# A change to a kernel

A Trainium2 kernel in raw Bass. Each change is traced through the code before it is run; then its result is given, and at the end why.

## The inputs

From the reference program:

~~~python
D_MODEL = 1024
BATCH = 1
SEQ = 512
DEPTH = 1
DEC_BATCH = 1
DEC_SEQ = 512
PAST_LEN = 128
RET_HEADS = 4
RET_DK = 128
RET_DV = 256
RET_CHUNK = 128
ATT_GROUPS = ((128, 1), (512, 4), (2048, 16))
ATT_HEADS_PER_GROUP = 8
ATT_HEADS = ATT_HEADS_PER_GROUP * len(ATT_GROUPS)
ATT_DH = 64
N_EXPERTS = 16
EC_CAPACITY_FACTOR = 2
EXPERT_HIDDEN = 2048
ROPE_THETA = 10000.0
EPS = 1e-6
N_BRANCHES = 2
RQ = RET_HEADS * RET_DK
RV = RET_HEADS * RET_DV
AQ = ATT_HEADS * ATT_DH
A_OUT = ATT_HEADS_PER_GROUP * ATT_DH
IN_COLS = 2 * RQ + 2 * RV + 3 * AQ + N_BRANCHES * D_MODEL
kernel_name = "hybrid_retention_dilated_attn_ec_moe_encoder"
_drawn_inputs = setup_inputs
def setup_inputs(seed: int = 0) -> dict:
    key = jax.random.key(seed)
    ks = jax.random.split(key, 20)
    f32 = jnp.float32
    def nrm(k, shape, scale):
        return jax.random.normal(k, shape, f32) * scale
    base_decay = jnp.log(1.0 - 2.0 ** (-5.0 - jnp.arange(RET_HEADS, dtype=f32)))
    return {
        "x_prompt": nrm(ks[0], (BATCH, SEQ, D_MODEL), 1.0),
        "x_sample": nrm(ks[1], (DEC_BATCH, DEC_SEQ, D_MODEL), 1.0),
        "norm_mix": 1.0 + nrm(ks[2], (DEPTH, D_MODEL), 0.02),
        "w_in": nrm(ks[3], (DEPTH, D_MODEL, IN_COLS), D_MODEL ** -0.5),
        "ret_log_decay_fwd": base_decay[None] * jnp.exp(nrm(ks[4], (DEPTH, RET_HEADS), 0.1)),
        "ret_log_decay_bwd": base_decay[None] * jnp.exp(nrm(ks[5], (DEPTH, RET_HEADS), 0.1)),
        "ret_norm": 1.0 + nrm(ks[6], (DEPTH, RV), 0.02),
        "w_ret_out": nrm(ks[7], (DEPTH, RV, D_MODEL), RV ** -0.5),
        "w_att_out": nrm(ks[8], (DEPTH, A_OUT, D_MODEL), A_OUT ** -0.5),
        "w_out": nrm(ks[9], (DEPTH, D_MODEL, D_MODEL), D_MODEL ** -0.5),
        "norm_ffn": 1.0 + nrm(ks[10], (DEPTH, D_MODEL), 0.02),
        "w_router": nrm(ks[11], (DEPTH, D_MODEL, N_EXPERTS), D_MODEL ** -0.5),
        "w_exp_gate": nrm(ks[12], (DEPTH, N_EXPERTS, D_MODEL, EXPERT_HIDDEN), D_MODEL ** -0.5),
        "w_exp_up": nrm(ks[13], (DEPTH, N_EXPERTS, D_MODEL, EXPERT_HIDDEN), D_MODEL ** -0.5),
        "w_exp_down": nrm(ks[14], (DEPTH, N_EXPERTS, EXPERT_HIDDEN, D_MODEL), EXPERT_HIDDEN ** -0.5),
        "norm_final": 1.0 + nrm(ks[15], (D_MODEL,), 0.02),
    }
def setup_inputs(seed=0):
    import zlib
    import numpy as np
    out = dict(_drawn_inputs(seed))
    spreads = {}
    factors = {'norm_mix': 3.18, 'ret_norm': 4.974, 'norm_ffn': 3.349, 'norm_final': 2.857}
    for name, (base, spread) in spreads.items():
        noise = np.random.default_rng([zlib.crc32(name.encode()), seed]).standard_normal(out[name].shape)
        drawn = base * np.exp(spread * noise) if base else spread * noise
        out[name] = __import__('jax').numpy.asarray(drawn.astype(out[name].dtype))
    for name, factor in factors.items():
        out[name] = (out[name] * factor).astype(out[name].dtype)
    return out
~~~

## The kernel

This version passes the check below. Parts that the changes do not touch are left out, as marked.

~~~python
from contextlib import ExitStack, contextmanager
import numpy as np
import concourse.bass as bass
from concourse import mybir
F32 = mybir.dt.float32
F32R = mybir.dt.float32r
BF16 = mybir.dt.bfloat16
F16 = mybir.dt.float16
U32 = mybir.dt.uint32
ALU = mybir.AluOpType
ACT = mybir.ActivationFunctionType
AXX = mybir.AxisListType.X
P = 128
D = 1024
KC = D // P
T = 512
NB = 2
NT = T // P
RH, RDK, RDV = 4, 128, 256
NG, HG, DH = 3, 8, 64
HP = HG // 2
NE, FH = 16, 2048
CAP = 2 * T // NE
RES = 4
WIN0 = 64
EPS = 1e-6
MASKED = -1.0e30
NA, NBC, NC = 256, 384, 256
UNIT = KC * NBC
HEADS_LOOP = RH - 1
PIECES = ((0, 3), (3, 6), (6, 8))
PER_HEAD = {"w": 6, "piece": 18, "proj": 24, "tr": 34, "sc": 20, "out": 6, "turn": 16, "rope": 16, "ret": 1,
            "score": 8, "step": 8, "link": 11}
PER_COL = {"w": 4, "piece": 4, "proj": 16, "mix": 4}
PER_BATCH = {"w": 44, "piece": 94, "proj": 176, "tr": 164, "sc": 80, "out": 28, "turn": 64, "rope": 64, "ret": 4,
             "score": 32, "step": 32, "mix": 16, "f": 8, "hi": 28, "lo": 20, "link": 54}
MK = 2
MN = 1024
RAW_SLOTS, SPLIT_SLOTS = 6, 4
UNITS = NE * 24
START = 1
class Tally:
    def __init__(self, slots=1):
        self.slots, self.items, self.laps, self.k = slots, 0, 0, 0
    def n(self, more=0):
        return self.items + (self.k + more)
    @property
    def slot(self):
        return self.k % self.slots
    @property
    def lap(self):
        return self.laps + self.k // self.slots
@contextmanager
def rolled(eng, count, tallies, per):
    with eng.Fori(0, count) as i:
        kept = {}
        for name, t in tallies.items():
            step = per.get(name, 0)
            assert step % t.slots == 0, name
            kept[name] = (t.items, t.laps, t.k)
            if step:
                t.items = t.items + i * step
                t.laps = t.laps + i * (step // t.slots)
        yield i
        for name, t in tallies.items():
            items, laps, k = kept[name]
            assert t.k - k == per.get(name, 0), (name, t.k - k, per.get(name, 0))
            t.items, t.laps, t.k = items, laps, k + count * per.get(name, 0)
def head_schedule(att, proj):
    tiles = [(u, i) for u in (range(3) if proj else (3,)) for i in range(NT)]
    out, behind = [], []
    def project(n):
        for _ in range(n):
            if tiles:
                u, i = tiles.pop(0)
                out.append(("P", u, i))
                if i < len(PIECES):
                    out.append(("W", i))
                if behind:
                    out.append(behind.pop(0))
                if u == 0:
                    behind.append(("R", 0, i))
    steps = 2 * NT
    for s in range(steps + 1):
        if att and s == 0:
            project(1)
        if att and s < steps:
            out.append(("S", s))
        if proj or s % 3:
            project(1)
        if att and s == NT + 1:
            out.append(("V", 0))
        if att and s > 0:
            out.append(("T", s - 1))
        project(1 if proj and s % 3 == 0 and s > 0 else 0)
    project(12)
    out.extend(behind)
    if att:
        out.append(("V", 1))
    return out
def retention_schedule():
# ... lines 102 to 104 left out
    for n in range(NG * NT):
        g, i = divmod(n, NT)
        out.append(("P", g, i))
        if i < len(PIECES):
            out.append(("W", i))
        if n in extra:
            out.append(extra[n])
        if behind:
            out.append(behind.pop(0))
        behind.append(("R", g, i))
    out.extend(behind)
    return out
def hybrid_encoder(nc, x, w_a, w_b, w_c, w_ca, w_d, w_router, gains, decays, norm_final,
# ... lines 118 to 120 left out
    with ctx:
        base = 16512
        cursor = [base]
        def put(name, shape, dt, at=None):
            size = int(np.prod(shape[1:])) * {F32: 4, F32R: 4, U32: 4, BF16: 2, F16: 2}[dt]
            size = -(-size // 32) * 32
            place = cursor[0] if at is None else at
            if at is None:
                cursor[0] += size
            return nc.alloc_sbuf_tensor_at(name, shape, dt, offset=place), place, size
        ident, _, _ = put("ident", [P, P], F32)
        rope_r, _, _ = put("rope_r", [P, NT, 2, RDK // 2], F32)
        rope_a, _, _ = put("rope_a", [P, RES, 2, DH // 2], F32)
        mask0, _, _ = put("mask0", [P, 7 * P], BF16)
        mask12, _, _ = put("mask12", [P, 2 * P], BF16)
        dist, _, _ = put("dist", [P, 2, 7 * P], F16)
        gain, _, _ = put("gain", [P, 3, KC], F32)
        decay_all, _, _ = put("decay_all", [P, RH, 2], F32)
        router, _, _ = put("router", [P, KC, NE], F32)
        small, small_at, _ = put("small", [P, 64], F32)
        aff_t, _, _ = put("aff_t", [NE, NB * T], F32)
        decay_cur = small[:, 0:2]
        ms = small[:, 4:8]
# ... lines 144 to 158 left out
        h_lo, _, _ = put("h_lo", [P, KC, T], F32R)
        ret_t, ret_at, _ = put("ret_t", [P, KC, T], F32)
        att_t, att_at, _ = put("att_t", [P, HP, T], F32)
        w_at = cursor[0]
        w_raw = [put(f"w_raw{i}", [P, UNIT], F32)[0] for i in range(2)]
        w_hi = [put(f"w_hi{i}", [P, UNIT], F32R)[0] for i in range(2)]
        w_lo = [put(f"w_lo{i}", [P, UNIT], F32R)[0] for i in range(2)]
        xt, _, _ = put("xt", [P, NT, D], F32, at=ret_at)
        merged, _, _ = put("merged", [P, NT, D], F32, at=ret_at)
        area = cursor[0]
        decay, _, _ = put("decay", [P, 7 * P], F32)
        qk_t = [put(f"qk_t{g}", [P, 2, T], F32)[0] for g in range(NG)]
        v_a = [put(f"v_a{g}", [P, RES, P], F32)[0] for g in range(NG)]
        prob = [put(f"prob{i}", [P, 6 * P], F32)[0] for i in range(2)]
        prob_t, _, _ = put("prob_t", [P, RES + 2, T], F32)
        rqk_t, _, _ = put("rqk_t", [P, 2, T], F32)
        v_r, _, _ = put("v_r", [P, NT, RDV], F32)
        swish, _, _ = put("swish", [P, NT, RDV], F32)
        sd, _, _ = put("sd", [P, NT, T], F32)
        rot1 = [put(f"rot1_{i}", [P, 256], F32)[0] for i in range(2)]
        rot2 = [put(f"rot2_{i}", [P, 256], F32)[0] for i in range(2)]
        assert cursor[0] <= 229344, cursor[0]
        top_end = cursor[0]
        cursor[0] = area
        r_hi, _, _ = put("r_hi", [P, KC, T], F32R)
        r_lo, _, _ = put("r_lo", [P, KC, T], F32R)
        cursor[0] = area
        norm2, _, _ = put("norm2", [P, NT, D], F32)
        norm2_t, _, _ = put("norm2_t", [P, 2, KC, P], F32)
        aff, _, _ = put("aff", [P, NT, NE], F32)
        tmp = [put(f"tmp{i}", [P, T], F32)[0] for i in range(2)]
        aff_pad, _, _ = put("aff_pad", [48, T], F32)
        best, _, _ = put("best", [48, CAP], F32)
        best_at, _, _ = put("best_at", [48, CAP], U32)
        best_f, _, _ = put("best_f", [48, CAP], F32)
        assert cursor[0] <= area + 65536
        cursor[0] = area + 32768
        a_hi, _, _ = put("a_hi", [P, HP, T], F32R)
        a_lo, _, _ = put("a_lo", [P, HP, T], F32R)
        gate_s = [put(f"gate_s{i}", [P, NT, NC], F32)[0] for i in range(2)]
        assert cursor[0] <= 229344
        cursor[0] = w_at
        m_raw = [put(f"m_raw{i}", [P, MK, MN], F32)[0] for i in range(RAW_SLOTS)]
        y_tile, _, _ = put("y_tile", [P, NB * NT, D], F32, at=w_at)
        out_tile = [put(f"out_tile{i}", [P, D], F32)[0] for i in range(2)]
        m_gate, _, _ = put("m_gate", [P, NE], F32)
        m_index, _, _ = put("m_index", [P, NE], U32)
        gate_now, _, _ = put("gate_now", [P, 8], F32)
        index_get, _, _ = put("index_get", [P, 8], U32)
        index_add, _, _ = put("index_add", [P, 8], U32)
        final_gain, _, _ = put("final_gain", [P, D], F32)
        assert cursor[0] <= area
        cursor[0] = h_at
        m_hi = [put(f"m_hi{i}", [P, MK, MN], F32R)[0] for i in range(SPLIT_SLOTS)]
        m_lo = [put(f"m_lo{i}", [P, MK, MN], F32R)[0] for i in range(2)]
        hid_hi, _, _ = put("hid_hi", [P, KC, P], F32R)
        assert cursor[0] <= att_at + 8192
        cursor[0] = area + 36864
        m_lo += [put(f"m_lo{i}", [P, MK, MN], F32R)[0] for i in range(2, SPLIT_SLOTS)]
        hid_lo, _, _ = put("hid_lo", [P, KC, P], F32R)
        assert cursor[0] <= 229344
        cursor[0] = area
        xs, _, _ = put("xs", [P, D], F32)
        xs_hi, _, _ = put("xs_hi", [P, KC, P], F32R)
        xs_lo, _, _ = put("xs_lo", [P, KC, P], F32R)
        m_swish, _, _ = put("m_swish", [P, MN], F32)
        hid, _, _ = put("hid", [P, MN], F32)
        scaled, _, _ = put("scaled", [P, D], F32)
        m_tmp = [put(f"m_tmp{i}", [P, T], F32)[0] for i in range(2)]
        assert cursor[0] <= area + 36864
        bank = [ctx.enter_context(nc.psum_tensor(f"bank{i}", [P, 2, 512], F32)) for i in range(4)]
        ps_proj, ps_tr, ps_sc, ps_out = bank
        ps_g, ps_t, ps_u, ps_d = bank
        def sem(name):
            return ctx.enter_context(nc.semaphore(name))
        s_const = sem("consts_loaded")
        s_x = [sem(f"x_loaded{i}") for i in range(NT)]
        s_xr = [sem(f"x_reloaded{i}") for i in range(NT)]
        s_wraw = [sem(f"weights_loaded{i}") for i in range(2)]
        s_whi = sem("weights_hi")
        s_wlo = [sem(f"weights_lo{i}") for i in range(2)]
        s_proj = sem("tile_projected")
        s_proj_free = [sem(f"projection_read{i}") for i in range(2)]
        s_tr = sem("transposed")
        s_tr_free = [sem(f"transposed_read{i}") for i in range(2)]
        s_sc = sem("scores_done")
        s_sc_free = [sem(f"scores_read{i}") for i in range(2)]
        s_out = sem("outputs_done")
        s_out_free = [sem(f"outputs_read{i}") for i in range(2)]
        s_gated = sem("outputs_gated")
        s_link = sem("vector_step_done")
        s_ms = sem("mean_square_ready")
        s_var = sem("inverse_variance_ready")
        s_rstd = sem("rstd_ready")
        s_xn = sem("tile_normalised")
        s_hi = sem("operand_hi")
        s_lo = sem("operand_lo")
        s_rope_x = sem("rotation_products")
        s_rope = sem("rotated")
        s_dexp = sem("decay_exponents")
# ... lines 259 to 267 left out
        s_gate = sem("first_gate_ready")
        s_n2 = sem("router_tile_normalised")
        s_shift = sem("router_shift")
        s_aff = sem("affinities")
        s_store_x = sem("mixed_tokens_stored")
        s_store_n = sem("normalised_tokens_stored")
        s_batch_stored = sem("batch_stored")
        s_best = sem("best_tokens")
        s_route = sem("routes_ready")
        s_mraw = [sem(f"expert_weights_loaded{i}") for i in range(RAW_SLOTS)]
        s_mhi = sem("expert_weights_hi")
        s_mlo = sem("expert_weights_lo")
        s_used = sem("expert_weights_used")
        s_mtr = sem("expert_transposed")
# ... lines 282 to 291 left out
        s_added_seen = sem("expert_output_add_seen")
        s_y = [sem(f"result_loaded{i}") for i in range(NB * NT)]
        s_ysq = sem("result_mean_square")
        s_yvar = sem("result_inverse_variance")
# ... lines 296 to 299 left out
        n_const = 10
        primed = [*s_wlo, s_batch_stored, s_n2, s_proj, *s_tr_free, s_lo, *s_proj_free, s_out,
                  *s_out_free, *s_sc_free, s_sm, s_merged, s_scaled, s_added_seen]
        def apart(eng, spacer):
            eng.sem_inc(spacer, 1)
        def mixer_tallies():
            return {"w": Tally(2), "proj": Tally(2), "tr": Tally(2), "sc": Tally(2), "out": Tally(2),
                    "turn": Tally(2), "rope": Tally(2), "ret": Tally(), "score": Tally(2),
                    "step": Tally(2), "mix": Tally(), "f": Tally(2), "hi": Tally(), "lo": Tally(),
                    "link": Tally(), "piece": Tally()}
        def some(*names):
            return {k: v for k, v in mixer_tallies().items() if k in names}
        def all_read(eng, frees, t):
            eng.wait_ge(frees[0], START + t.lap + t.slot)
            eng.wait_ge(frees[1], START + t.lap)
        def residual_added(eng, proj, i):
            eng.wait_ge(s_proj_free[i % 2], START + proj.lap - 1 + i // 2)
        def thirds(a, groups):
            return a.rearrange("p (g h d) -> p g h d", g=groups, h=2)
        block = ctx.enter_context(nc.Block())
        @block.sync
        def _(sp):
            for dst, src in ((ident[:, :], ident_c), (rope_r[:, :, :, :], rope_r_c),
                             (rope_a[:, :, :, :], rope_a_c), (mask0[:, :], mask0_c),
                             (mask12[:, :], mask12_c), (dist[:, :, :], dist_c), (gain[:, :, :], gains),
                             (decay_all[:, :, :], decays), (router[:, :, :], w_router)):
                sp.dma_start(dst, src).then_inc(s_const, 16)
            t = {"w": Tally(2)}
            w = t["w"]
            def load_unit(src, size):
                sp.wait_ge(s_wlo[w.slot], START + w.lap)
                sp.dma_start(w_raw[w.slot][:, 0:size], src).then_inc(s_wraw[w.slot], 16)
                w.k += 1
            def load_head(h):
                for u in range(3):
                    load_unit(w_a[h, u], KC * NA)
                for u in range(3):
                    load_unit(w_b[h, u], KC * NBC)
            with rolled(sp, NB, t, PER_BATCH) as b:
                sp.wait_ge(s_batch_stored, START + b)
                sp.wait_ge(s_n2, START + b * NT)
                apart(sp, s_apart_sp)
                for i in range(NT):
                    sp.dma_start(xt[:, i, :], x[b, i]).then_inc(s_x[i], 16)
                load_head(0)
                with rolled(sp, HEADS_LOOP, t, {"w": 6}) as h:
                    load_head(h + 1)
                with rolled(sp, D // NC, t, {"w": 4}) as n:
                    for u in range(3):
                        load_unit(w_c[n, u], KC * NC)
                    load_unit(w_ca[n], HP * NC)
                for n in range(D // NC):
                    load_unit(w_d[n], KC * NC)
                    if n == 1:
                        sp.wait_ge(s_tr, b * PER_BATCH["tr"] + 152)
                        apart(sp, s_apart_sp)
                        for i in range(NT):
                            sp.dma_start(xt[:, i, :], x[b, i]).then_inc(s_xr[i], 16)
            sp.wait_ge(s_proj, START + NB * PER_BATCH["proj"])
            sp.dma_start(final_gain[:, :], norm_final).then_inc(s_const, 16)
            mt = {"raw": Tally(RAW_SLOTS), "unit": Tally()}
            def load_expert_unit(src):
                raw, unit = mt["raw"], mt["unit"]
                if unit.k >= RAW_SLOTS:
                    sp.wait_ge(s_mlo, unit.n(1 - RAW_SLOTS))
                    apart(sp, s_apart_sp)
                sp.dma_start(m_raw[raw.slot][:, :, :], src.rearrange("(c p) n -> p c n", p=P))\
                    .then_inc(s_mraw[raw.slot], 16)
                raw.k += 1
                unit.k += 1
            def load_in(weights, e, f):
                for j in range(4):
                    load_expert_unit(weights[e, MK * P * j:MK * P * (j + 1), MN * f:MN * (f + 1)])
            def load_down(e, f):
                for j in range(4):
                    row = MN * f + MK * P * j
                    load_expert_unit(w_down[e, row:row + MK * P, :])
            def load_expert(e, last):
                load_in(w_gate, e, 1)
                load_in(w_up, e, 1)
                load_down(e, 0)
                if not last:
                    load_in(w_gate, e + 1, 0)
                    load_in(w_up, e + 1, 0)
                load_down(e, 1)
            load_in(w_gate, 0, 0)
            load_in(w_up, 0, 0)
            with rolled(sp, NE - 1, mt, {"raw": 24, "unit": 24}) as e:
                load_expert(e, False)
            load_expert(NE - 1, True)
            sp.wait_ge(s_added, 16 * NE)
            sp.wait_ge(s_mlo, UNITS)
            for i in range(NB * NT):
                sp.dma_start(y_tile[:, i, :], y[P * i:P * (i + 1), :]).then_inc(s_y[i], 16)
            for i in range(NB * NT):
                sp.wait_ge(s_yout, i + 1)
                sp.dma_start(out[i // NT, i % NT], out_tile[i % 2][:, :]).then_inc(s_stored[i % 2], 16)
            for i in range(2):
                sp.wait_ge(s_stored[i], 16 * NB * NT // 2)
        @block.gpsimd
        def _(pool):
            for each in primed:
                pool.sem_inc(each, START)
            t = some("turn", "mix", "proj")
            turn, mix, proj = t["turn"], t["mix"], t["proj"]
            def add_rotation():
                pool.wait_ge(s_rope_x, turn.n(1))
                pool.tensor_tensor(rot1[turn.slot][:, :], rot1[turn.slot][:, :], rot2[turn.slot][:, :],
                                   ALU.add).then_inc(s_rope, 1)
                turn.k += 1
            def add_rotations():
                for _ in range(NT + NG * NT):
                    add_rotation()
                proj.k += PER_HEAD["proj"]
            with rolled(pool, NB, t, PER_BATCH) as b:
                add_rotations()
                with rolled(pool, HEADS_LOOP, t, {"turn": 16, "proj": 24}):
                    add_rotations()
                pool.wait_ge(s_lo, START + b * PER_BATCH["lo"] + 20)
                apart(pool, s_apart_pool)
                with rolled(pool, D // NC, t, {"mix": 4, "proj": 16}) as n:
                    proj.k += 3 * NT
                    for i in range(NT):
                        pool.wait_ge(s_proj_free[proj.slot], START + proj.lap + 1)
                        pool.tensor_tensor(merged[:, i, bass.ds(n * NC, NC)], gate_s[0][:, i, :],
                                           gate_s[1][:, i, :], ALU.add).then_inc(s_merged, 1)
                        mix.k += 1
                        proj.k += 1
                proj.k += NT * (D // NC)
                for i in range(NT):
                    residual_added(pool, proj, i)
                    apart(pool, s_apart_pool)
                    pool.dma_start(y[bass.ds(b * T + i * P, P), :], xt[:, i, :]).then_inc(s_store_x, 16)
                for i in range(NT):
                    pool.wait_ge(s_n2, START + b * NT + i + 1)
                    apart(pool, s_apart_pool)
                    pool.dma_start(normed[bass.ds(b * T + i * P, P), :], norm2[:, i, :])\
                        .then_inc(s_store_n, 16)
                pool.wait_ge(s_store_x, b * (16 * NT) + 16 * NT)
                pool.wait_ge(s_store_n, b * (16 * NT) + 16 * NT)
                pool.sem_inc(s_batch_stored, 1)
            pool.wait_ge(s_store_x, 16 * NB * NT)
            pool.wait_ge(s_route, 1)
            def expert(e, last):
                if not last:
                    pool.wait_ge(s_mtr, e * 6 + 2)
                    pool.wait_ge(s_gather, e * 16 + 16)
                    pool.tensor_copy(index_get[:, 0:1], m_index[:, bass.ds(e + 1, 1)])\
                        .then_inc(s_igot, 1)
                    pool.wait_ge(s_igot, e * 2 + 2)
                    apart(pool, s_apart_pool)
                    pool.indirect_dma_start(
                        out=xs[:, :], out_offset=None, in_=normed,
                        in_offset=bass.IndirectOffsetOnAxis(ap=index_get[:, 0:1], axis=0)
                    ).then_inc(s_gather, 16)
                pool.tensor_copy(index_add[:, 0:1], m_index[:, bass.ds(e, 1)]).then_inc(s_igot, 1)
                pool.wait_ge(s_igot, e * 2 + (3 if not last else 2))
                pool.wait_ge(s_scaled, START + e + 1)
                apart(pool, s_apart_pool)
                pool.indirect_dma_start(
                    out=y, out_offset=bass.IndirectOffsetOnAxis(ap=index_add[:, 0:1], axis=0),
                    in_=scaled[:, :], in_offset=None, compute_op=ALU.add
                ).then_inc(s_added, 16)
                pool.wait_ge(s_added, e * 16 + 16)
                pool.sem_inc(s_added_seen, 1)
            pool.tensor_copy(index_get[:, 0:1], m_index[:, 0:1]).then_inc(s_igot, 1)
            pool.wait_ge(s_igot, 1)
            pool.indirect_dma_start(
                out=xs[:, :], out_offset=None, in_=normed,
                in_offset=bass.IndirectOffsetOnAxis(ap=index_get[:, 0:1], axis=0)
            ).then_inc(s_gather, 16)
            with pool.Fori(0, NE - 1) as e:
                expert(e, False)
            expert(NE - 1, True)
        @block.tensor
        def _(pe):
            t = some("w", "proj", "tr", "sc", "out", "rope", "ret", "step")
            w, proj, tr, sc, outs = t["w"], t["proj"], t["tr"], t["sc"], t["out"]
            def project(cols, chunks, hi, lo, tokens):
                sl = w.slot
                wh = w_hi[sl][:, 0:chunks * cols].rearrange("p (c n) -> p c n", c=chunks)
                wl = w_lo[sl][:, 0:chunks * cols].rearrange("p (c n) -> p c n", c=chunks)
                pe.wait_ge(s_proj_free[proj.slot], START + proj.lap)
                for c in range(chunks):
                    for n, (a, v) in enumerate(((hi, wh), (hi, wl), (lo, wh))):
                        last = pe.matmul(ps_proj[:, proj.slot, 0:cols], a[:, c, tokens], v[:, c, :],
                                         start=c == n == 0, stop=c == chunks - 1 and n == 2)
                last.then_inc(s_proj, 1)
                proj.k += 1
            def unit_ready():
                pe.wait_ge(s_wlo[w.slot], START + w.lap + 1)
            def transposes(ins, rows=P, cols=P):
                pe.wait_ge(s_tr_free[tr.slot], START + tr.lap)
                for j, a in enumerate(ins):
                    last = pe.transpose(ps_tr[0:cols, tr.slot, rows * j:rows * (j + 1)], a,
                                        ident[0:rows, 0:rows])
                last.then_inc(s_tr, 1)
                tr.k += 1
            def natural(i):
                return slice(i * P, (i + 1) * P)
            def residue(i):
                return slice(i, T, RES)
# ... lines 502 to 585 left out
            pe.wait_ge(s_const, 16 * (n_const - 1))
            with rolled(pe, NB, t, PER_BATCH) as b:
                for i in range(NT):
                    pe.wait_ge(s_xn, b * NT + i + 1)
# ... lines 590 to 598 left out
                def columns(last):
                    for u in (1, 2, 3) if last else (1, 2, 3, 0):
                        unit_ready()
                        if u == 2:
                            pe.wait_ge(s_lo, START + b * PER_BATCH["lo"] + 20)
                        for i in range(NT):
                            if u < 3:
                                a, l = ((h_hi, h_lo), (h_hi, h_lo), (r_hi, r_lo))[u]
                                project(NC, KC, a, l, natural(i))
                            else:
                                project(NC, HP, a_hi, a_lo, natural(i))
                        w.k += 1
# ... lines 611 to 623 left out
                for i in range(NT):
                    pe.wait_ge(s_n2, START + b * NT + i + 1)
                    for half in range(2):
                        transposes([norm2[:, i, natural(4 * half + j)] for j in range(4)])
# ... lines 628 to 642 left out
            pe.wait_ge(s_route, 1)
            mt = {"unit": Tally(), "slot": Tally(SPLIT_SLOTS), "tr": Tally(), "step": Tally(), "op": Tally()}
            unit, slot, mtr, step, op = mt["unit"], mt["slot"], mt["tr"], mt["step"], mt["op"]
            def use(ps, hi, lo, chunk, first, last):
                pe.wait_ge(s_mlo, unit.n(1))
                wh, wl = m_hi[slot.slot], m_lo[slot.slot]
                for k in range(MK):
                    for n, (a, v) in enumerate(((hi, wh), (hi, wl), (lo, wh))):
                        for half in range(2):
                            mm = pe.matmul(ps[:, half, :], a[:, chunk + k, :],
                                           v[:, k, 512 * half:512 * (half + 1)],
                                           start=first and k == n == 0,
                                           stop=last and k == MK - 1 and n == 2)
                mm.then_inc(s_used, 1)
                unit.k += 1
                slot.k += 1
            def gate_cols():
                pe.wait_ge(s_sg, step.n())
                for j in range(4):
                    use(ps_g, xs_hi, xs_lo, MK * j, j == 0, j == 3)
            def up_cols():
                pe.wait_ge(s_hid, step.n())
                for j in range(4):
                    use(ps_u, xs_hi, xs_lo, MK * j, j == 0, j == 3)
                step.k += 1
            def expert_transposes(ins):
                for half in range(2):
                    if mtr.k >= 2:
                        pe.wait_ge(s_tlo, mtr.n(-1))
                    for j in range(4):
                        last = pe.transpose(ps_t[:, half, natural(j)], ins[:, natural(4 * half + j)],
                                            ident[:, :])
                    last.then_inc(s_mtr, 1)
                    mtr.k += 1
            def hidden_transposes(nth):
                pe.wait_ge(s_hid, nth)
                expert_transposes(hid)
            def token_transposes(nth):
                pe.wait_ge(s_gather, nth)
                expert_transposes(xs)
            def operand_ready():
                pe.wait_ge(s_tlo, mtr.n())
            def down(e, f):
                operand_ready()
                if f == 0:
                    pe.wait_ge(s_scaled, START + e)
                for j in range(4):
                    use(ps_d, hid_hi, hid_lo, MK * j, f == 0 and j == 0, f == 1 and j == 3)
            def expert(e, last):
                gate_cols()
                hidden_transposes(e * 2 + 1)
                up_cols()
                if not last:
                    token_transposes(e * 16 + 32)
                down(e, 0)
                if not last:
                    gate_cols()
                hidden_transposes(e * 2 + 2)
                if not last:
                    up_cols()
                down(e, 1)
# ... lines 704 to 706 left out
            up_cols()
            with rolled(pe, NE - 1, mt, {"unit": 24, "slot": 24, "tr": 6, "step": 2}) as e:
                expert(e, False)
            expert(NE - 1, True)
        @block.scalar
        def _(act):
            t = some("w", "proj", "tr", "sc", "out", "turn", "ret", "score", "mix", "hi")
            w, proj, tr, outs = t["w"], t["proj"], t["tr"], t["out"]
            def split_unit(size, part=None):
                lo, hi = (0, 8) if part is None else PIECES[part]
                cols = slice(size // 8 * lo, size // 8 * hi)
                act.wait_ge(s_wraw[w.slot], w.lap * 16 + 16)
                act.wait_ge(s_proj, START + w.items * NT + (NT * (w.k - 1) if w.k >= 2 else 0))
                act.activation(w_hi[w.slot][:, cols], w_raw[w.slot][:, cols], ACT.Copy)\
                    .then_inc(s_whi, 1)
                if hi == 8:
                    w.k += 1
            def operand_hi(dst, src, scale=1.0):
                act.activation(dst, src, ACT.Copy, scale=scale).then_inc(s_hi, 1)
                t["hi"].k += 1
            def run(schedule, kind, sizes):
                ret, score = t["ret"], t["score"]
                sizes = list(sizes)
                for what, *arg in schedule:
# ... lines 731 to 805 left out
                    elif what == "A":
                        tr.k += 1
                        if arg[0] == 1:
                            ret.k += 1
                assert not sizes
            act.wait_ge(s_const, 16 * (n_const - 1))
            with rolled(act, NB, t, PER_BATCH) as b:
                act.wait_ge(s_batch_stored, START + b)
                for i in range(NT):
# ... lines 815 to 838 left out
                def outputs_hi(chunks):
                    for c in chunks:
                        if c < KC:
                            operand_hi(r_hi[:, c, :], ret_t[:, c, :], gain[:, 2, c:c + 1])
                        else:
                            operand_hi(a_hi[:, c - KC, :], att_t[:, c - KC, :])
                def gate(u, i):
                    act.wait_ge(s_proj, START + proj.n(1))
                    act.activation(gate_s[u][:, i, :], ps_proj[:, proj.slot, 0:NC], ACT.Sigmoid)\
                        .then_inc(s_proj_free[proj.slot], 1)
# ... lines 849 to 897 left out
                tr.k += 3 * NT
            mt = {"raw": Tally(RAW_SLOTS), "slot": Tally(SPLIT_SLOTS), "unit": Tally(), "done": Tally(),
                  "tr": Tally(), "step": Tally()}
            raw, slot, unit, done, mtr, step = mt.values()
            def split_units():
                for _ in range(4):
                    act.wait_ge(s_mraw[raw.slot], raw.lap * 16 + 16)
                    if unit.k >= SPLIT_SLOTS:
                        act.wait_ge(s_used, unit.n(1 - SPLIT_SLOTS))
                    act.activation(m_hi[slot.slot][:, :, :], m_raw[raw.slot][:, :, :], ACT.Copy)\
                        .then_inc(s_mhi, 1)
                    for x in (raw, slot, unit):
                        x.k += 1
            def swish_step():
                act.wait_ge(s_used, done.n())
                act.wait_ge(s_hid, step.n())
                act.activation(m_swish[:, :], ps_g[:, :, :], ACT.Silu).then_inc(s_sg, 1)
                step.k += 1
            def hidden_hi():
                for half in range(2):
                    act.wait_ge(s_mtr, mtr.n(1))
                    act.activation(hid_hi[:, 4 * half:4 * half + 4, :], ps_t[:, half, :], ACT.Copy)\
                        .then_inc(s_thi, 1)
                    mtr.k += 1
            def tokens_hi(nth):
                for half in range(2):
                    act.wait_ge(s_mf, nth + half)
                    act.activation(xs_hi[:, 4 * half:4 * half + 4, :], m_tmp[half][:, :], ACT.Copy)\
                        .then_inc(s_thi, 1)
                    mtr.k += 1
            def after(units=4):
                done.k += units
            def expert(e, last):
                after()
                split_units()
                swish_step()
                hidden_hi()
                after()
                split_units()
                if not last:
                    tokens_hi(e * 2 + 3)
                after()
                split_units()
                if not last:
                    after()
                    split_units()
                    swish_step()
                hidden_hi()
                if not last:
                    after()
                    split_units()
                after()
                if not last:
                    split_units()
                act.activation(gate_now[:, 0:1], m_gate[:, bass.ds(e, 1)], ACT.Copy).then_inc(s_gnow, 1)
                act.wait_ge(s_gnow, e + 1)
                act.wait_ge(s_used, done.n())
                act.wait_ge(s_added_seen, START + e)
                act.activation(scaled[:, :], ps_d[:, :, :], ACT.Copy, scale=gate_now[:, 0:1])\
                    .then_inc(s_scaled, 1)
            split_units()
            act.wait_ge(s_route, 1)
            tokens_hi(1)
            after()
            split_units()
            swish_step()
            after()
            split_units()
            per = {"raw": 24, "slot": 24, "unit": 24, "done": 24, "tr": 6, "step": 2}
            with rolled(act, NE - 1, mt, per) as e:
                expert(e, False)
            expert(NE - 1, True)
            for i in range(NB * NT):
                act.wait_ge(s_y[i], 16)
                act.wait_ge(s_ysq, i)
# ... lines 973 to 977 left out
        def _(dve):
# ... lines 979 to 981 left out
            def then(ins):
                ins.then_inc(s_link, 1)
                link.k += 1
                dve.wait_ge(s_link, link.n())
            def split_unit(size, part=None):
                lo, hi = (0, 8) if part is None else PIECES[part]
                cols = slice(size // 8 * lo, size // 8 * hi)
                dve.wait_ge(s_whi, t["piece"].n(1))
                ins = dve.tensor_tensor(w_lo[w.slot][:, cols], w_raw[w.slot][:, cols],
                                        w_hi[w.slot][:, cols].bitcast(F32), ALU.subtract)
                t["piece"].k += 1
                if hi == 8:
                    ins.then_inc(s_wlo[w.slot], 1)
                    w.k += 1
            def inverse(dst, src, width):
                then(dve.tensor_scalar(dst, src, 1.0 / width, EPS, ALU.mult, ALU.add))
                return dve.reciprocal(dst, dst)
# ... lines 999 to 1012 left out
            def scale_step():
                i = t["step"].slot
                dve.wait_ge(s_exp, t["step"].n(1))
                then(dve.reciprocal(pinv[:, i:i + 1], psum_row[:, i:i + 1]))
                dve.tensor_scalar(prob[i][:, :], prob[i][:, :], pinv[:, i:i + 1], None, ALU.mult)\
                    .then_inc(s_prob, 1)
                t["step"].k += 1
# ... lines 1020 to 1125 left out
            def operand_lo(dst, src, hi, scale=None):
                dve.wait_ge(s_hi, t["hi"].n(1))
                if scale is None:
                    ins = dve.tensor_tensor(dst, src, hi.bitcast(F32), ALU.subtract)
                else:
                    ins = dve.scalar_tensor_tensor(dst, src, scale, hi.bitcast(F32), ALU.mult, ALU.subtract)
                t["hi"].k += 1
                return ins
            dve.wait_ge(s_const, 16 * (n_const - 1))
            with rolled(dve, NB, t, PER_BATCH) as b:
                dve.wait_ge(s_ms, b * (2 * NT) + NT)
                inverse(ms_inv, ms, D).then_inc(s_var, 1)
# ... lines 1138 to 1143 left out
                def gained(i, half, which, dst, slot):
                    dve.tensor_tensor(dst, ps_tr[:, slot, :].rearrange("p (c n) -> p c n", c=4),
                                      gain[:, which, 4 * half:4 * half + 4].unsqueeze(2)
                                      .to_broadcast([P, 4, P]), ALU.mult).then_inc(s_tr_free[slot], 1)
                def hidden_operand_lo(i, half):
                    operand_lo(h_lo[:, 4 * half:4 * half + 4, P * i:P * (i + 1)],
                               tmp[t["lo"].k % 2][:, :].rearrange("p (c n) -> p c n", c=4),
                               h_hi[:, 4 * half:4 * half + 4, P * i:P * (i + 1)]).then_inc(s_lo, 1)
                    t["lo"].k += 1
# ... lines 1153 to 1170 left out
                def outputs_lo(chunks):
                    for c in chunks:
                        if c < KC:
                            ins = operand_lo(r_lo[:, c, :], ret_t[:, c, :], r_hi[:, c, :], gain[:, 2, c:c + 1])
                        else:
                            ins = operand_lo(a_lo[:, c - KC, :], att_t[:, c - KC, :], a_hi[:, c - KC, :])
                        ins.then_inc(s_lo, 1)
                        t["lo"].k += 1
# ... lines 1179 to 1219 left out
                        dve.tensor_tensor(dst, ps_proj[:, proj.slot, 0:NC], dst, ALU.add)\
                            .then_inc(s_proj_free[proj.slot], 1)
                        proj.k += 1
                        if i == 1 and n < D // NC - 1:
                            split_unit(KC * NC)
                dve.wait_ge(s_ms, b * (2 * NT) + 2 * NT)
                inverse(ms_inv, ms, D).then_inc(s_var, 1)
                dve.wait_ge(s_rstd, b * 2 + 2)
                for i in range(NT):
                    dve.tensor_scalar(norm2[:, i, :], xt[:, i, :], rstd[:, i:i + 1], None, ALU.mult)\
                        .then_inc(s_n2, 1)
                for i in range(NT):
                    for half in range(2):
                        dve.wait_ge(s_tr, tr.n(1))
                        gained(i, half, 1, norm2_t[:, i % 2, 4 * half:4 * half + 4, :], tr.slot)
                        tr.k += 1
                    dve.wait_ge(s_out, START + outs.n(1))
                    then(dve.reduce_max(soft[:, i:i + 1], ps_out[:, outs.slot, 0:NE], AXX))
                    dve.tensor_scalar(soft[:, i:i + 1], soft[:, i:i + 1], -1.0, None, ALU.mult)\
                        .then_inc(s_shift, 1)
                    dve.wait_ge(s_out_free[outs.slot], START + outs.lap + 1)
                    outs.k += 1
                    then(dve.reciprocal(soft_inv[:, i:i + 1], soft_sum[:, i:i + 1]))
                    dve.tensor_scalar(aff[:, i, :], aff[:, i, :], soft_inv[:, i:i + 1], None, ALU.mult)\
                        .then_inc(s_aff, 1)
                for i in range(NT):
                    dve.wait_ge(s_tr, tr.n(1))
                    dve.tensor_copy(aff_t[:, bass.ds(b * T + i * P, P)], ps_tr[0:NE, tr.slot, 0:P])\
                        .then_inc(s_tr_free[tr.slot], 1)
                    tr.k += 1
            all_read(dve, s_tr_free, tr)
            then(dve.memset(aff_pad[:, :], 0.0))
            dve.tensor_copy(aff_pad[0:NE, :], aff_t[:, 0:T])
            then(dve.tensor_copy(aff_pad[32:32 + NE, :], aff_t[:, T:2 * T]))
            for r in range(CAP // 8):
                eight = slice(8 * r, 8 * r + 8)
                then(dve.max(best[:, eight], aff_pad[:, :]))
                then(dve.max_index(best_at[:, eight], best[:, eight], aff_pad[:, :]))
                then(dve.match_replace(aff_pad[:, :], best[:, eight], aff_pad[:, :], -1.0))
            dve.tensor_copy(best_f[:, :], best_at[:, :]).then_inc(s_best, 1)
            dve.wait_ge(s_tr, tr.n(1))
            dve.tensor_copy(m_gate[0:CAP, :], ps_tr[0:CAP, tr.slot, 0:NE])
            then(dve.tensor_copy(m_gate[CAP:2 * CAP, :], ps_tr[0:CAP, tr.slot, 32:32 + NE]))
            tr.k += 1
            dve.wait_ge(s_tr, tr.n(1))
            dve.tensor_copy(m_index[0:CAP, :], ps_tr[0:CAP, tr.slot, 0:NE])
            dve.tensor_scalar(m_index[CAP:2 * CAP, :], ps_tr[0:CAP, tr.slot, 32:32 + NE], float(T), None,
                              ALU.add).then_inc(s_route, 1)
            mt = {"raw": Tally(RAW_SLOTS), "slot": Tally(SPLIT_SLOTS), "unit": Tally(), "done": Tally(),
                  "tr": Tally(), "step": Tally()}
            raw, slot, unit, done, mtr, step = mt.values()
            def split_units():
                for _ in range(4):
                    dve.wait_ge(s_mhi, unit.n(1))
                    dve.tensor_tensor(m_lo[slot.slot][:, :, :], m_raw[raw.slot][:, :, :],
                                      m_hi[slot.slot][:, :, :].bitcast(F32), ALU.subtract)\
                        .then_inc(s_mlo, 1)
                    for x in (raw, slot, unit):
                        x.k += 1
            def hidden_step():
                dve.wait_ge(s_used, done.n())
                dve.wait_ge(s_sg, step.n(1))
                dve.wait_ge(s_mtr, mtr.n())
                dve.tensor_tensor(hid[:, :].rearrange("p (a n) -> p a n", a=2), ps_u[:, :, :],
                                  m_swish[:, :].rearrange("p (a n) -> p a n", a=2), ALU.mult)\
                    .then_inc(s_hid, 1)
                step.k += 1
            def part(a, half):
                return a[:, 4 * half:4 * half + 4, :]
            def hidden_lo():
                for half in range(2):
                    dve.wait_ge(s_thi, mtr.n(1))
                    dve.tensor_tensor(part(hid_lo, half), ps_t[:, half, :].rearrange("p (c n) -> p c n", c=4),
                                      part(hid_hi, half).bitcast(F32), ALU.subtract).then_inc(s_tlo, 1)
                    mtr.k += 1
            def tokens_lo():
                for half in range(2):
                    dve.wait_ge(s_mtr, mtr.n(half + 1))
                    dve.tensor_tensor(m_tmp[half][:, :].rearrange("p (c n) -> p c n", c=4),
                                      ps_t[:, half, :].rearrange("p (c n) -> p c n", c=4),
                                      gain[:, 1, 4 * half:4 * half + 4].unsqueeze(2)
                                      .to_broadcast([P, 4, P]), ALU.mult).then_inc(s_mf, 1)
                for half in range(2):
                    dve.wait_ge(s_thi, mtr.n(1))
                    dve.tensor_tensor(part(xs_lo, half), m_tmp[half][:, :].rearrange("p (c n) -> p c n", c=4),
                                      part(xs_hi, half).bitcast(F32), ALU.subtract).then_inc(s_tlo, 1)
                    mtr.k += 1
            def after():
                done.k += 4
            def expert(last):
                after()
                split_units()
                hidden_lo()
                after()
                split_units()
                hidden_step()
                if not last:
                    tokens_lo()
                after()
                split_units()
                if not last:
                    after()
                    split_units()
                hidden_lo()
                if not last:
                    after()
                    split_units()
                    hidden_step()
                after()
                if not last:
                    split_units()
            dve.wait_ge(s_store_x, 16 * NB * NT)
            split_units()
            tokens_lo()
            after()
            split_units()
            after()
            split_units()
            hidden_step()
            per = {"raw": 24, "slot": 24, "unit": 24, "done": 24, "tr": 6, "step": 2}
            with rolled(dve, NE - 1, mt, per):
                expert(False)
            expert(True)
            dve.wait_ge(s_ysq, NB * NT)
            then(dve.tensor_scalar(y_inv, y_ms, 1.0 / D, EPS, ALU.mult, ALU.add))
            dve.reciprocal(y_inv, y_inv).then_inc(s_yvar, 1)
            dve.wait_ge(s_yrstd, 1)
            dve.wait_ge(s_const, 16 * n_const)
            for i in range(NB * NT):
                if i >= 2:
                    dve.wait_ge(s_stored[i % 2], 16 * (i // 2))
                dve.scalar_tensor_tensor(out_tile[i % 2][:, :], y_tile[:, i, :], y_ms[:, i:i + 1],
                                         final_gain[:, :], ALU.mult, ALU.mult).then_inc(s_yout, 1)
def rope_tables():
    f = np.float32
    ret_inv = f(1.0) / np.power(f(10000.0), np.linspace(0.0, 1.0, RDK // 2, dtype=f))
    att_inv = np.power(10000.0, -np.arange(0, DH, 2) / DH).astype(f)
    p, r = np.arange(P)[:, None], np.arange(RES)[None, :]
    ret = ((p + P * r).astype(f)[..., None] * ret_inv).astype(np.float64)
    att = ((RES * p + r).astype(f)[..., None] * att_inv).astype(np.float64)
    return [np.stack([np.cos(a), np.sin(a)], axis=2).astype(f) for a in (ret, att)]
def masks():
    q, k = np.arange(P)[:, None, None], np.arange(P)[None, None, :]
    shift = np.arange(-(RES - 1), RES)[None, :, None]
    near = np.abs(RES * (k - q) + shift) <= WIN0
    first = np.where(near, 0.0, MASKED).reshape(P, 7 * P)
    gap = np.arange(P)[None, :] - np.arange(P)[:, None]
    second = np.where(np.concatenate([np.abs(gap) <= WIN0, gap % RES == 0], axis=1), 0.0, MASKED)
    return first.astype(mybir.dt.np(BF16)), second.astype(mybir.dt.np(BF16))
def distances():
    d = np.arange(7 * P)[None, :] - (NT - 1) * P - np.arange(P)[:, None]
    return np.stack([np.maximum(d, 0), np.maximum(-d, 0)], axis=1).astype(np.float16)
def units(w):
    n, rows, cols = w.shape
    return np.ascontiguousarray(w.reshape(n, rows // P, P, cols).transpose(0, 2, 1, 3).reshape(n, P, -1))
def kernel(**inputs):
# ... lines 1376 to 1383 left out
    def cols(m, at, n):
        return m[:, at:at + n]
# ... lines 1386 to 1399 left out
    final = np.ascontiguousarray(np.broadcast_to(a["norm_final"][None, :], (P, D)))
    x = np.concatenate([a["x_prompt"], a["x_sample"]]).reshape(NB, NT, P, D)
    rope_r, rope_a = rope_tables()
    mask0, mask12 = masks()
# ... lines 1404 to 1413 left out
    args = [nc.dram_tensor(n, v.shape, mybir.dt.from_np(v.dtype), kind="ExternalInput").ap()
            for n, v in ins.items()]
    normed = nc.dram_tensor("normed", (NB * T, D), F32, kind="Internal").ap()
    y = nc.dram_tensor("y", (NB * T, D), F32, kind="Internal").ap()
    out = nc.dram_tensor("out", (NB, NT, P, D), F32, kind="ExternalOutput").ap()
    hybrid_encoder(nc, *args, normed, y, out)
    r = run_bass_kernel_spmd(nc, [ins], core_ids=[0])
    got = np.asarray(r.results[0]["out"]).reshape(NB, T, D)
    return got[0:1], got[1:2]
~~~

## The check

Each version is built for the chip and then run in the instruction-level simulator with its race detector on. The run must end, and the outputs must be finite and agree with the reference within bounds. A version can fail by a data race, a semaphore race, a deadlock, NaN or inf, wrong values, a read of memory that it has not written, or a refusal by the build. The simulator fills memory that was never written with NaN and refuses most reads of bytes that still belong to an earlier tile.

## Change 1, to the kernel above

~~~diff
--- before.py
+++ after.py
@@ -36,7 +36,7 @@
              "score": 32, "step": 32, "mix": 16, "f": 8, "hi": 28, "lo": 20, "link": 54}
 MK = 2
 MN = 1024
-RAW_SLOTS, SPLIT_SLOTS = 6, 4
+RAW_SLOTS, SPLIT_SLOTS = 8, 4
 UNITS = NE * 24
 START = 1
 class Tally:
@@ -198,7 +198,7 @@
         gate_s = [put(f"gate_s{i}", [P, NT, NC], F32)[0] for i in range(2)]
         assert cursor[0] <= 229344
         cursor[0] = w_at
-        m_raw = [put(f"m_raw{i}", [P, MK, MN], F32)[0] for i in range(RAW_SLOTS)]
+        m_raw = [put(f"m_raw{i}", [P, MK, MN], F32)[0] for i in range(RAW_SLOTS - 1)]
         y_tile, _, _ = put("y_tile", [P, NB * NT, D], F32, at=w_at)
         out_tile = [put(f"out_tile{i}", [P, D], F32)[0] for i in range(2)]
         m_gate, _, _ = put("m_gate", [P, NE], F32)
@@ -210,12 +210,17 @@
         assert cursor[0] <= area
         cursor[0] = h_at
         m_hi = [put(f"m_hi{i}", [P, MK, MN], F32R)[0] for i in range(SPLIT_SLOTS)]
-        m_lo = [put(f"m_lo{i}", [P, MK, MN], F32R)[0] for i in range(2)]
+        assert cursor[0] <= ret_at
+        cursor[0] = ret_at
         hid_hi, _, _ = put("hid_hi", [P, KC, P], F32R)
-        assert cursor[0] <= att_at + 8192
+        hid_lo, _, _ = put("hid_lo", [P, KC, P], F32R)
+        m_raw.append(put(f"m_raw{RAW_SLOTS - 1}", [P, MK, MN], F32)[0])
+        assert cursor[0] <= att_at
+        cursor[0] = att_at
+        m_lo = [put("m_lo0", [P, MK, MN], F32R)[0]]
+        assert cursor[0] <= w_at
         cursor[0] = area + 36864
-        m_lo += [put(f"m_lo{i}", [P, MK, MN], F32R)[0] for i in range(2, SPLIT_SLOTS)]
-        hid_lo, _, _ = put("hid_lo", [P, KC, P], F32R)
+        m_lo += [put(f"m_lo{i}", [P, MK, MN], F32R)[0] for i in range(1, SPLIT_SLOTS)]
         assert cursor[0] <= 229344
         cursor[0] = area
         xs, _, _ = put("xs", [P, D], F32)
@@ -360,6 +365,8 @@
             mt = {"raw": Tally(RAW_SLOTS), "unit": Tally()}
             def load_expert_unit(src):
                 raw, unit = mt["raw"], mt["unit"]
+                if unit.k == RAW_SLOTS - 1:
+                    sp.wait_ge(s_store_x, 16 * NB * NT)
                 if unit.k >= RAW_SLOTS:
                     sp.wait_ge(s_mlo, unit.n(1 - RAW_SLOTS))
                     apart(sp, s_apart_sp)
@@ -438,6 +445,10 @@
                 pool.wait_ge(s_store_x, b * (16 * NT) + 16 * NT)
                 pool.wait_ge(s_store_n, b * (16 * NT) + 16 * NT)
                 pool.sem_inc(s_batch_stored, 1)
+            for i in range(SPLIT_SLOTS):
+                pool.wait_ge(s_mhi, i + 1)
+                pool.tensor_tensor(m_lo[i][:, :, :], m_raw[i][:, :, :], m_hi[i][:, :, :].bitcast(F32),
+                                   ALU.subtract).then_inc(s_mlo, 1)
             pool.wait_ge(s_store_x, 16 * NB * NT)
             pool.wait_ge(s_route, 1)
             def expert(e, last):
@@ -1257,6 +1268,7 @@
                 then(dve.max_index(best_at[:, eight], best[:, eight], aff_pad[:, :]))
                 then(dve.match_replace(aff_pad[:, :], best[:, eight], aff_pad[:, :], -1.0))
             dve.tensor_copy(best_f[:, :], best_at[:, :]).then_inc(s_best, 1)
+            dve.wait_ge(s_store_x, 16 * NB * NT)
             dve.wait_ge(s_tr, tr.n(1))
             dve.tensor_copy(m_gate[0:CAP, :], ps_tr[0:CAP, tr.slot, 0:NE])
             then(dve.tensor_copy(m_gate[CAP:2 * CAP, :], ps_tr[0:CAP, tr.slot, 32:32 + NE]))
@@ -1328,8 +1340,8 @@
                 after()
                 if not last:
                     split_units()
-            dve.wait_ge(s_store_x, 16 * NB * NT)
-            split_units()
+            for x in (raw, slot, unit):
+                x.k += SPLIT_SLOTS
             tokens_lo()
             after()
             split_units()
~~~

### Trace

**Step 1. Inventory, in diff order.**
- `RAW_SLOTS` goes from 6 to 8, which touches the `raw` tallies, `s_mraw` and the SP reuse distance.
- `m_raw0..6` are placed from `w_at`. `out_tile`, `m_gate`, `m_index`, `gate_now`, the index tiles and `final_gain` move up 8192 bytes.
- `hid_hi`, `hid_lo` and `m_raw7` go to `ret_at`, `m_lo0` to `att_at`, and `m_lo1..3` to `area + 36864`.
- SP gains a wait on `s_store_x` at `unit.k == 7`.
- Pool gains four subtractions that write `m_lo[0..3]` and raise `s_mlo`.
- DVE waits for `s_store_x` before writing `m_gate`; its opening `s_store_x` wait and `split_units()` become a tally advance of 4.

**Step 2. Tallies with eight slots.** `rolled` asserts `step % t.slots == 0`, and 24 % 8 = 0, so three laps pass per expert. On SP the units before the loop are k = 0..7, filling slots 0..7. In the loop k starts at 8 and slot 0 is loaded after `unit.n(1 - 8)` = 1. In the middle trip i = 7, the first load waits for 168 + 1 = 169, which is the split of the unit eight earlier. ACT and DVE start at k = 0 and k = 4 and reach the same slots. The counts agree.

**Step 3. Space.** `m_raw` takes 7 × 8192 = 57344. Adding `out_tile` gives 65536, the small tiles 224, `final_gain` 4096: 69856, against 73728 up to `area`. At `ret_at`, 4096 + 4096 + 8192 = 16384, exactly the size of `ret_t`, so the cursor equals `att_at` and the assert holds. `m_lo0` takes 8192, exactly `att_t`. The `m_hi` tiles take 32768, the size of `h_hi` plus `h_lo`; `h_at` itself is set in left-out lines, but `h_lo` is printed directly before `ret_t`. `m_lo1..3` end at `area + 61440`, while the attention tiles already end at `area + 65024` under the assert of 229344. All of it fits.

**Step 4. Moved tiles in the weight area.** Does `final_gain` at `w_at + 65760` hit live `w_lo1` bytes (61440 to 73728)? SP first waits `s_proj` for START + 352, raised by completed matmuls, the last readers of the split weights. `m_raw6` at 49152 lies over `w_lo0` and is behind the same wait. `y_tile` covers 32768 bytes, hence only `m_raw0..3`, and its loads wait for `s_mlo` = 384. These placements are ordered.

**Step 5. Pool subtractions.** All operands are in SBUF, which GpSimd may access, and both inputs are 4-byte. `m_raw[i]` and `m_hi[i]` are written before `s_mhi` reaches i + 1. `m_lo0` lies over `att_t`, whose last users, `outputs_hi` and `outputs_lo`, precede ACT's `s_mhi` increments and DVE's `s_n2` increments, and Pool has waited for both. `m_lo1..3` cover `a_hi`, `a_lo`, `gate_s` and older attention tiles. PE's reads of `a_hi` and `a_lo` precede the last projections, whose `s_proj_free` increments Pool waits for. `gate_s` is last read by Pool's additions, whose `s_merged` increments PE waits for before its last projections. The norm tiles end at `area + 31744`, below `area + 36864`. Nothing overlaps there.

**Step 6. Two engines raising `s_mlo`.** Could DVE's increment for unit 4 overtake Pool's for unit 1? The `s_mhi` = 5 wait implies `s_used` ≥ 1. DVE also runs `tokens_lo()` first. It waits on `s_mtr`, PE transposes `xs` only after `s_gather`, and Pool issues that gather after its own subtractions and the `s_igot` wait on a later Pool copy. The Trainium skill's GPSIMD page warns that consecutive Pool instructions are not a barrier between cores, yet completion needs all eight cores, and each core does its share in order. The copy's completion therefore follows the fourth subtraction. The increments are ordered.

**Step 7. Deadlock.** Pool waits for `s_mhi` 1..4 before `s_route`. ACT's first `split_units()` comes before its `s_route` wait and needs only loads 0..3. DVE's route work needs no Pool result beyond the stores. SP's wait at unit 7 needs the stores already issued by Pool. No cycle appears.

**Step 8. `hid_hi` and `hid_lo` over `xt[:, 0:2, :]`.** DVE now waits for `s_store_x` ≥ 128 before raising `s_route`, and ACT waits for `s_route` before any hidden operand. DVE's own reads of `xt` are earlier in its stream. This closes for compute writers.

**Step 9. `m_raw7` over `xt[:, 2:4, :]`.** `m_raw7` starts at `ret_at + 8192` and covers tiles 2 and 3 of `xt` exactly. Its writer is an SP DMA. Who still reads those bytes in batch 1? There are the stores `y[...] <- xt[:, i, :]`, and DVE's `dve.tensor_scalar(norm2[:, i, :], xt[:, i, :], rstd[:, i:i + 1], ...)` with i = 2, 3.

SP's waits up to this DMA are `s_proj` ≥ START + 352 and `s_store_x` ≥ 128. The first is reached when PE ends the last output projection, before the final residual add. The second counts stores that Pool issues after `residual_added(pool, proj, i)`, which waits only for `s_proj_free`, raised by DVE's residual adds. After those adds DVE still waits for `s_ms`, runs `inverse`, waits for `s_rstd`, and only then reads `xt` for `norm2`.

Does anything carry those reads to SP? `s_n2` is raised by them, but SP waits for it only at the top of a batch: with b = 1 the value is START + 4, which is batch 0. Pool waits for START + 8 only after issuing all four x stores, so their completion says nothing of `norm2`. `s_store_n` would carry the order, but SP never waits for it. At k = 7 the test `unit.k >= RAW_SLOTS` is false, so no `s_mlo` wait applies either. SP's code is printed whole, hence no hidden wait can help.

The DMA write of `m_raw7` and DVE's reads of `xt[:, 2, :]` and `xt[:, 3, :]` are unordered.

**Step 10. Was this ordered before?** Previously the bytes at `ret_at` held `m_lo0` and `m_lo1`, written by DVE after its own `norm2` reads, so the `s_store_x` wait had only to cover the stores. With a DMA as writer, the reliance on DVE's own waits is gone.

**Step 11. Weighing.** Placement, tallies, `s_mlo` increments and the Pool operands hold. The fault is the missing order between the unit 7 load and `norm2`'s reads of `xt`. It exists structurally, though seven 1 MiB loads ahead may delay the actual overlap, so values could come out right in one timing. A race detector that judges by synchronisation should report it before any output is compared. The forecast is a data race on `xt` / `m_raw7`.

Verdict before the run: it fails with a data race (chance of passing: 12 in 100).

### Result

The version failed with a data race.

~~~text
RaceCondition: Single-core race (core 0)
WRITE(m_raw7_127) without proper synchronization with prior op READ(xt_70) which is DVE instruction #1471, but this WRITE is only synchronized with DVE instructions through #1466. The current op is SDMA packets on HWDGE queue of SP (qSPDynamicHW) engines 0,1,2,3,4,5,6,7,8,9,10,11,12,13,14,15 (#121 on engine 0).
Prior Instruction I-8513 : DVE TensorScalarPtr out=[dt.float32@norm2_92_set+2048:[[4096, 128], [1, 1024]]] in=[dt.float32@xt_70_set+2048:[[4096, 128], [1, 1024]], dt.float32@small_58_set+10:[[64, 128], [1, 1]]] op0=AluOpType.mult reverse0=False op1=AluOpType.bypass reverse1=False apply_transpose=False is_tensor_scalar_addr=False is_scalar_tensor_tensor=False is_tensor_tensor_scan=False negate_second_output=False  update:S[router_tile_normalised]++1
Current Instruction I-334 :  SP DMACopy wait:S[mixed_tokens_stored]>=128 out=[dt.float32@m_raw7_127_set:[[2048, 128], [1024, 2], [1, 1024]]] in=[dt.float32@in_w_exp_up_set+1572864:[[2048, 128], [262144, 2], [1, 1024]]] queue=qSPDynamicHW mode=Copy oob_is_err=True cce_op=AluOpType.bypass single_packet=False ant_dge_precooked=True  update:S[expert_weights_loaded7]+=16
~~~

## Trying a fix

Step 9 found it. DVE #1471 reads `xt` at 2048 elements, tile 2; SP is ordered only through #1466. Current I-334 loads unit 7 (1572864 = row 768 × 2048) after `s_store_x` ≥ 128. The repair must carry `norm2`'s reads to SP: `s_n2` ≥ 9.

~~~diff
--- before.py
+++ after.py
@@ -367,4 +367,5 @@
                 raw, unit = mt["raw"], mt["unit"]
                 if unit.k == RAW_SLOTS - 1:
+                    sp.wait_ge(s_n2, START + NB * NT)
                     sp.wait_ge(s_store_x, 16 * NB * NT)
                 if unit.k >= RAW_SLOTS:
~~~

The value 9 is the priming 1 plus eight `norm2` increments, so the load follows every DVE read of `xt`; the kept wait covers the stores. `norm2` needs no expert unit in the printed code, so no cycle appears. No space or count changes. Two constant waits before an SP DMA already occur before the `y_tile` loads. The remaining risk is a hidden fault, chiefly in Pool and DVE sharing `s_mlo`. Chance of passing: 83 in 100.

The patched version passed the check.

The run confirms that this one wait on `s_n2`, kept beside the store wait, lets the version pass; the patched version was not run on a chip. The patch cures the fault: 9 comes with the last read at risk, so the order added is no more than needed. It gives up only the overlap of the unit 7 load with `norm2`, and no part of the change.

## Why change 1 failed

The rule is that a tile's bytes may go to a new writer only when every earlier use of them is ordered before the write, for example by a wait on the writer's queue or by a chain of waits through other engines that reaches it. It follows from the code; the Trainium skill's architecture page adds that engines meet only through semaphores and that unsynchronised access is a real hazard. A store's completion proves the store's own read and nothing of a compute read that comes after the store's trigger.

In the first kernel these bytes were `m_lo1`, which DVE wrote itself, later in its own stream and behind waits that cover those reads.

A chip could normalise expert weights instead of tokens, though seven earlier 1 MiB loads may hide it; not run.

The trace in hindsight. Step 9 decided it, and the message and the passing run bear it out. Recounted, and they hold: 69856 of 73728 bytes in the weight area, 16384 at `ret_at`, 61440 for the end of `m_lo3`, 31744 for the norm tiles, and `s_mlo` 169 at i = 7.

Step 3 takes the span at `h_at` without its left-out lines; the printed `assert cursor[0] <= ret_at` held in the build. Step 6 relies on PE's first transposes of `xs`, whose call is in left-out lines. Step 9's list of readers omits whatever feeds `s_ms`, whose lines are left out; DVE waits for `s_ms` before `norm2`, so the new wait likely covers those reads too.

The patched version keeps the Pool subtractions, both engines raising `s_mlo`, and the placements, so the doubts weighed in steps 5 to 7 showed no fault in the simulator.

To carry over. When bytes pass to a new writer, above all when a DMA takes over bytes that a compute engine formerly rewrote in its own order, list every earlier use of them and find for each the order that reaches the new writer's queue. One wait may cover several uses, directly or through another engine's waits.
